# Hybrid layer of biased attention, gated linear recurrence and memory cross-attention

A Trainium2 kernel in Tile, and a series of changes to it. Each change is traced through the code, then its result is given.

The kernel normalises and transposes `x` into `hT`, and runs a flat list of projection jobs, each cut into chunks of four 128-row k tiles. Weights arrive by DMA into three `raw` buffers, are split on ScalarE and VectorE into high and low parts in three `wt` buffers, and are multiplied on TensorE into two `pm` PSUM buffers with three products per pair of operands. Beside the jobs run Python generators called lanes (`pairs_lane`, `rw_lane`, `attn_a`, `attn_c`), which `step_lanes` advances once per chunk, and again inside `force` and `drain`, and which use six `psd` PSUM buffers. Flags, `wait` and `force` fix the order in which the code writes its instructions under `tc.manual_schedule()`, and the framework derives the semaphores and tile slots from that order. SBUF pools are closed and replaced at `lora_evac`, `open_p2`, `open_p3` and `open_p4`, and the last jobs add the residual, after which the final norm is applied.

## The inputs

The reference program's inputs, by name, type and shape:

~~~text
x: float32 [1, 256, 2048]
mem: float32 [1, 256, 2048]
rel_bias: float32 [32, 12]
norm_g: float32 [1, 2048]
mem_norm_g: float32 [1, 2048]
w_in: float32 [1, 2048, 20672]
rw_mu_r: float32 [1, 1536]
rw_mu_k: float32 [1, 1536]
rw_mu_v: float32 [1, 1536]
rw_mu_w: float32 [1, 96]
rw_mu_a: float32 [1, 96]
rw_w0: float32 [1, 1536]
rw_w_decay2: float32 [1, 96, 1536]
rw_a0: float32 [1, 1536]
rw_w_aaa2: float32 [1, 96, 1536]
rw_k_k: float32 [1, 1536]
rw_k_a: float32 [1, 1536]
rw_r_k: float32 [1, 24, 64]
rw_lnx_w: float32 [1, 1536]
rw_lnx_b: float32 [1, 1536]
w_mem_kv: float32 [1, 2048, 2048]
w_proj_a: float32 [1, 1536, 2048]
w_proj_b: float32 [1, 1536, 2048]
w_proj_c: float32 [1, 1024, 2048]
w_out: float32 [1, 2048, 2048]
final_norm_g: float32 [2048]
~~~

## The kernel

This version passes the check below.

~~~python
import math
from collections import deque
from contextlib import ExitStack
import numpy as np
import concourse.bass as bass
import concourse.tile as tile
from concourse import mybir
from concourse._compat import with_exitstack
FT = mybir.dt.float32
FR = mybir.dt.float32r
AF = mybir.ActivationFunctionType
OP = mybir.AluOpType
AX = mybir.AxisListType
T = 256
D = 2048
HA = 12
BW = 1536
NG = 6
KC = 4
CW = 256
NEG = -1.0e30
DECAY = -math.exp(-0.5)
def bucket_onehot():
    dist = 255 - np.arange(256)
    nf = np.maximum(dist, 16).astype(np.float32)
    large = 16 + (np.log(nf / np.float32(16)) / np.float32(math.log(8.0)) * np.float32(16)).astype(np.int32)
    b = np.where(dist < 16, dist, np.minimum(large, 31))
    return (np.arange(32)[:, None] == b[None, :]).astype(np.float32)
@with_exitstack
def tile_hybrid(ctx: ExitStack, tc: tile.TileContext, x, mem, rel_bias, norm_g, mem_norm_g, w_in,
                mu_r, mu_k, mu_v, mu_w, mu_a, w0, w_decay2, a0, w_aaa2, k_k, k_a, r_k, lnx_w, lnx_b,
                w_mem_kv, w_proj_a, w_proj_b, w_proj_c, w_out, final_norm_g, onehot, out):
    nc = tc.nc
    pe, act, dve, pool = nc.tensor, nc.scalar, nc.vector, nc.gpsimd
    const = ctx.enter_context(tc.tile_pool(name="const", bufs=1))
    big = ctx.enter_context(tc.tile_pool(name="big", bufs=1))
    wp = ctx.enter_context(tc.tile_pool(name="wp", bufs=1))
    stat = ctx.enter_context(tc.tile_pool(name="stat", bufs=2))
    psum = ctx.enter_context(tc.tile_pool(name="psum", bufs=1, space=bass.MemoryType.PSUM))
    dram = ctx.enter_context(tc.tile_pool(name="dram", bufs=1, space=bass.MemoryType.DRAM))
    ctx.enter_context(tc.manual_schedule())
    def ps_main():
        return psum.tile([128, 512], FT, name="pm", bufs=2)
    def ps_side():
        return psum.tile([128, 512], FT, name="psd", bufs=6)
    hT = big.tile([128, 16, 2, 256], FR, name="hT")
    ya = big.tile([128, 12, 256], FT, name="ya")
    yb = big.tile([128, 12, 256], FT, name="yb")
    p0 = ExitStack()
    xp = p0.enter_context(tc.tile_pool(name="xp", bufs=1))
    x_sb = xp.tile([128, 2, D], FT, name="x_sb")
    xv = x[0].rearrange("(t p) d -> p t d", p=128)
    for h in range(2):
        for t in range(2):
            cs = slice(h * D // 2, (h + 1) * D // 2)
            (nc.scalar if t else nc.sync).dma_start(x_sb[:, t, cs], xv[:, t, cs])
    ident = const.tile([128, 128], FT, name="ident")
    pool.memset(ident, 1.0)
    pool.affine_select(ident, ident, pattern=[[1, 128]], compare_op=OP.is_equal, fill=0.0,
                       base=0, channel_multiplier=-1)
    epsc = const.tile([128, 2], FT, name="epsc")
    pool.memset(epsc[:, 0:1], 1e-6)
    pool.memset(epsc[:, 1:2], 64e-5)
    warm = const.tile([128, 1], FT, name="warm")
    def load_sqrt():
        act.activation(warm, epsc[:, 0:1], AF.Sqrt)
    load_sqrt()
    def flat(ap):
        n = 1
        for s in ap.shape:
            n *= s
        return bass.AP(tensor=ap.tensor, offset=ap.offset, ap=[[128, n // 128], [1, 128]])
    PC = {}
    def load_params(which, tag, eng):
        prow = xp.tile([128, 128], FT, name="prow" + tag)
        pool.memset(prow, 0.0)
        r0 = 0
        for nm, ap, n in which:
            if n:
                eng.dma_start(prow[r0:r0 + n, :], flat(ap))
            else:
                eng.dma_start(prow[r0:r0 + 1, 0:96], ap)
                n = 1
            PC[nm] = (tag, r0)
            r0 += n
        return prow
    par = {}
    def turn_params(prow, tag):
        p = ps_side()
        pe.transpose(p[:, 0:128], prow, ident)
        par[tag] = const.tile([128, 128], FT, name="par" + tag)
        dve.tensor_copy(par[tag], p[:, 0:128])
    def pcol(nm, i, n=128):
        tag, c = PC[nm]
        return par[tag][0:n, c + i:c + i + 1]
    prow1 = load_params((("g", norm_g, 16), ("mg", mem_norm_g, 16)), "1", nc.scalar)
    def rsqrt_a(ss, n, scale, eps, tag):
        s = stat.tile([128, n], FT, name="rs_s" + tag)
        act.activation(s, ss, AF.Sqrt, scale=scale, bias=epsc[:, eps:eps + 1])
        v = stat.tile([128, n], FT, name="rs_v" + tag)
        dve.tensor_scalar(v, ss, scale, (1e-6, 64e-5)[eps], op0=OP.mult, op1=OP.add)
        return v, s
    def rsqrt_b(v, s, n, tag):
        r = stat.tile([128, n], FT, name="rs_r" + tag)
        dve.reciprocal(r, s)
        dve.tensor_tensor(s, r, r, OP.mult)
        dve.scalar_tensor_tensor(s, s, -0.5, v, op0=OP.mult, op1=OP.mult)
        dve.scalar_tensor_tensor(r, s, 1.5, r, op0=OP.add, op1=OP.mult)
        return r
    def norm_T(src, g_nm, dst, scr, mid=None):
        ss = stat.tile([128, 2], FT, name="nt_ss")
        sp = stat.tile([128, 2, 2], FT, name="nt_sp")
        H = D // 2
        for h in range(2):
            for t in range(2):
                q = src[:, t, h * H:(h + 1) * H]
                if t:
                    dve.scalar_tensor_tensor(scr[:, t], q, 1.0, q, op0=OP.mult, op1=OP.mult, accum_out=sp[:, t, h:h + 1])
                else:
                    act.activation(scr[:, t], q, AF.Square, accum_out=sp[:, t, h:h + 1])
            if not mid:
                yield 1
        dve.tensor_reduce(ss, sp, AX.X, OP.add)
        v, s = rsqrt_a(ss, 2, 1.0 / D, 0, "n")
        rstd = rsqrt_b(v, s, 2, "n")
        for h in range(2):
            cs = slice(h * H, (h + 1) * H)
            act.activation(src[:, 0, cs], src[:, 0, cs], AF.Copy, scale=rstd[:, 0:1])
            dve.tensor_scalar(src[:, 1, cs], src[:, 1, cs], rstd[:, 1:2], None, op0=OP.mult)
        if mid:
            mid()
        yield 1
        for k in range(0, 16, 4):
            ps = []
            for b in range(2):
                p = ps_side()
                pv = p.rearrange("p (a t c) -> p a t c", a=2, t=2)
                for a in range(2):
                    for t in range(2):
                        f = k + 2 * b + a
                        pe.transpose(pv[:, a, t], src[:, t, f * 128:(f + 1) * 128], ident)
                ps.append(p)
            for i in range(4):
                g = pcol(g_nm, k + i)
                q = ps[i // 2][:, (i % 2) * 256:(i % 2) * 256 + 256]
                act.activation(dst[:, k + i, 0], q, AF.Copy, scale=g)
                dve.scalar_tensor_tensor(dst[:, k + i, 1], q, g, dst[:, k + i, 0].bitcast(FT),
                                         op0=OP.mult, op1=OP.subtract)
            yield 1
    def split(dst, src):
        act.activation(dst[:, :, 0], src, AF.Copy)
        dve.tensor_tensor(dst[:, :, 1], src, dst[:, :, 0].bitcast(FT), OP.subtract)
    flags = {}
    lanes = []
    clock = [0]
    def add_lane(gen, rest=0):
        lanes.append([clock[0] + rest, gen])
    def later(rest, fn, *a):
        def g():
            fn(*a)
            yield 1
        add_lane(g(), rest)
    def step_lanes():
        clock[0] += 1
        for ln in list(lanes):
            if ln[0] > clock[0]:
                continue
            try:
                d = next(ln[1])
                ln[0] = clock[0] + (d or 1)
            except StopIteration:
                lanes.remove(ln)
    def force(*keys):
        n = 0
        while not all(k in flags for k in keys):
            step_lanes()
            n += 1
            assert n < 3000, (keys, "stuck")
        if n:
            print("forced", n, keys)
    def drain():
        n = 0
        while lanes:
            step_lanes()
            n += 1
            assert n < 3000, "stuck"
        if n:
            print("drained", n)
    def wait(*keys):
        while not all(k in flags for k in keys):
            yield 1
    class Job:
        def __init__(self, w, c0, n, kt, a, evac, mode="fm", m=128, before=None, pre=None):
            self.w, self.c0, self.n, self.kt, self.a = w, c0, n, kt, a
            self.evac, self.mode, self.m, self.before, self.pre = evac, mode, m, before, pre
    RAWA, SPA = 3, 2
    seq = []
    at = {"dma": 0, "split": 0}
    raws, wts = {}, {}
    def issue_dma():
        i = at["dma"]
        j, c = seq[i]
        r = wp.tile([128, KC, CW], FT, name="raw", bufs=RAWA)
        W = j.w.shape[-1]
        nc.sync.dma_start(r[:, :, 0:j.n], bass.AP(tensor=j.w.tensor, offset=j.w.offset + c * KC * 128 * W + j.c0,
                                                  ap=[[W, 128], [128 * W, KC], [1, j.n]]))
        raws[i] = r
        at["dma"] += 1
    def issue_split():
        i = at["split"]
        j, c = seq[i]
        w = wp.tile([128, KC, 2, CW], FR, name="wt", bufs=SPA + 1)
        r = raws.pop(i)
        act.activation(w[:, :, 0, 0:j.n], r[:, :, 0:j.n], AF.Copy)
        dve.tensor_tensor(w[:, :, 1, 0:j.n], r[:, :, 0:j.n], w[:, :, 0, 0:j.n].bitcast(FT), OP.subtract)
        wts[i] = w
        at["split"] += 1
    def prefetch(i):
        while True:
            if at["dma"] < len(seq) and at["dma"] - at["split"] < RAWA:
                issue_dma()
            elif at["split"] < min(at["dma"], i + SPA + 1, 2 * i + 1):
                issue_split()
            else:
                break
    def issue_mm(i):
        j, c = seq[i]
        if c == 0:
            if j.before:
                j.before()
            j.ps = ps_main()
        if j.pre:
            j.pre(c)
        nch = j.kt // KC
        w = wts.pop(i)
        a = j.a() if callable(j.a) else j.a
        for f in range(2):
            o = j.ps[0:j.m, f * 256:(f + 1) * 256]
            for k in range(KC):
                kt = c * KC + k
                first = c == 0 and k == 0
                last = c == nch - 1 and k == KC - 1
                if j.mode == "fm":
                    wh = w[:, k, 0, f * j.m:(f + 1) * j.m]
                    wl = w[:, k, 1, f * j.m:(f + 1) * j.m]
                    ops = ((wh, a[:, kt, 0]), (wh, a[:, kt, 1]), (wl, a[:, kt, 0]))
                else:
                    ah = a[:, kt, 0, f * 128:(f + 1) * 128]
                    al = a[:, kt, 1, f * 128:(f + 1) * 128]
                    ops = ((ah, w[:, k, 0]), (ah, w[:, k, 1]), (al, w[:, k, 0]))
                for n, (l, r) in enumerate(ops):
                    pe.matmul(o, l, r, start=(first and f == 0 and n == 0), stop=(last and n == 2),
                              skip_group_check=True)
        if c == nch - 1:
            j.evac(j.ps)
            del j.ps
    def two(p):
        return p.rearrange("p (a t) -> p a t", a=2)
    w_in2, wm2 = w_in[0], w_mem_kv[0]
    QA, KA, VA, ZA = 0, 1536, 3072, 4608
    RB, KB, VB, ZB = 6144, 7680, 9216, 10752
    LW, QC, ZC, GT = 12288, 12480, 13504, 14528
    E = {}
    p1 = ExitStack()
    def open_p1():
        nm = [0]
        rw = p1.enter_context(tc.tile_pool(name="rw", bufs=1))
        E["rw"] = rw
        for k, sh in (("GS", [128, 8, 4, 128]), ("XF", [128, 8, 128]), ("X64", [64, 8, 64]),
                      ("Z16", [128, 8, 32])):
            E[k] = rw.tile(sh, FT, name=k)
        pool.memset(E["GS"][64:128, :, :, 0:64], 0.0)
        for k in ("XF", "X64", "Z16"):
            pool.memset(E[k], 0.0)
        for k, n in (("lw", 97), ("la", 96)):
            E[k] = rw.tile([n, 256], FT, name=k + "_t")
    msk = const.tile([128, 2, 128], FT, name="msk")
    tri = const.tile([128, 130], FT, name="tri")
    ind = const.tile([128, 2], FT, name="ind")
    row16 = const.tile([128, 1], FT, name="row16")
    fd = dram.tile([HA, 128, 385], FT, name="fd")
    def consts_lane():
        prow2 = load_params((("mur", mu_r, 12), ("muk", mu_k, 12), ("muv", mu_v, 12), ("a0", a0, 12),
                             ("kk", k_k, 12), ("ka", k_a, 12), ("rk", r_k, 12), ("muw", mu_w, 0),
                             ("mua", mu_a, 0)), "2", pool)
        rb = xp.tile([32, HA], FT, name="rb")
        oh = xp.tile([32, 256], FT, name="oh")
        pool.dma_start(rb, rel_bias)
        pool.dma_start(oh, onehot)
        pool.memset(msk, 1.0)
        pool.affine_select(msk[:, 0], msk[:, 0], pattern=[[1, 128]], compare_op=OP.is_gt, fill=0.0,
                           base=0, channel_multiplier=-1)
        pool.affine_select(msk[:, 1], msk[:, 1], pattern=[[1, 128]], compare_op=OP.is_ge, fill=0.0,
                           base=0, channel_multiplier=-1)
        pool.memset(tri, DECAY)
        pool.affine_select(tri, tri, pattern=[[1, 130]], compare_op=OP.is_gt, fill=0.0,
                           base=0, channel_multiplier=-1)
        pool.tensor_scalar(tri[0:64], tri[0:64], -DECAY, None, op0=OP.add)
        pool.memset(ind, 0.0)
        pool.memset(ind[0:64, 0:1], 1.0)
        pool.memset(ind[64:128, 1:2], 1.0)
        fb = xp.tile([HA, 1, 385], FT, name="fb")
        pool.memset(fb[:, 0, 256:385], NEG)
        yield 2
        turn_params(prow2, "2")
        c = PC["a0"][1]
        dve.tensor_scalar(par["2"][:, c:c + 12], par["2"][:, c:c + 12], 0.5, None, op0=OP.mult)
        p = ps_side()
        dve.tensor_reduce(row16, ident.rearrange("p (d e i) -> p e d i", d=4, e=2)[:, 1], AX.XY, OP.add)
        pe.matmul(p[0:HA, 0:256], rb, oh, start=True, stop=True)
        dve.tensor_copy(fb[:, 0, 0:256], p[0:HA, 0:256])
        pool.dma_start(fd, fb.to_broadcast([HA, 128, 385]))
        yield 1
    def shift_lerp(dst, ps, mu, done, m=128):
        rw = E["rw"]
        n = len(mu)
        raw = rw.tile([128, 2, 257], FT, name="lraw")
        pool.memset(raw[0:m, 0:n, 0:1], 0.0)
        act.activation(raw[0:m, 0:n, 1:257], ps, AF.Copy)
        d = rw.tile([128, 2, 256], FT, name="ld")
        pool.tensor_tensor(d[0:m, 0:n], raw[0:m, 0:n, 0:256], raw[0:m, 0:n, 1:257], OP.subtract)
        def fin():
            for i in range(n):
                dve.scalar_tensor_tensor(dst[i], d[0:m, i], mu[i], raw[0:m, i, 1:257], op0=OP.mult, op1=OP.add)
            done()
        later(2, fin)
    def lora_evac(ps):
        p0.close()
        open_p1()
        pool.memset(E["lw"][96:97, :], 1.0)
        def done():
            act.activation(E["lw"][0:96], E["lw"][0:96], AF.Tanh)
            flags["lora"] = True
        shift_lerp([E["lw"][0:96], E["la"]], two(ps)[0:96], [pcol("muw", 0, 96), pcol("mua", 0, 96)], done, m=96)
    St = {}
    def rkv_evac(g, nm, mu):
        def f(ps):
            if g:
                force(("rkv_free", g - 1))
            t = E["rw"].tile([128, 2, 256], FT, name=nm)
            St[nm, g] = t
            def done():
                flags[nm, g] = True
            shift_lerp([t[:, 0], t[:, 1]], two(ps), [pcol(mu, 2 * g), pcol(mu, 2 * g + 1)], done)
        return f
    def silu_evac(g, nm, free):
        def f(ps):
            if g:
                force((free, g - 1))
            z = E["rw"].tile([128, 2, 256], FT, name=nm)
            act.activation(z, two(ps), AF.Sigmoid)
            St[nm, g] = z
            def fin():
                dve.tensor_tensor(z, two(ps), z, OP.mult)
                flags[nm, g] = True
            later(1, fin)
        return f
    def keep_evac(nm, g):
        def f(ps):
            if g:
                force(("attn", g - 1))
            t = E["rw"].tile([128, 2, 256], FT, name=nm)
            act.activation(t, two(ps), AF.Copy)
            St[nm, g] = t
            later(1, lambda: flags.update({(nm, g): True}))
        return f
    def pairs_lane(g):
        rw = E["rw"]
        c0 = g * 256
        yield from wait("lora")
        if g:
            yield from wait(("decay_free", g - 1))
        wd = rw.tile([97, 256], FT, name="wd")
        wa = rw.tile([96, 256], FT, name="wa")
        pool.dma_start(wd[0:96], w_decay2[0][:, c0:c0 + 256])
        pool.dma_start(wd[96:97], w0[:, c0:c0 + 256])
        pool.dma_start(wa, w_aaa2[0][:, c0:c0 + 256])
        yield 3
        p = ps_side()
        for t in range(2):
            pe.matmul(p[:, t * 256:(t + 1) * 256], E["lw"][:, t * 128:(t + 1) * 128], wd, start=True, stop=True)
        sg = rw.tile([128, 2, 256], FT, name="sg")
        act.activation(sg, two(p), AF.Tanh, scale=0.5)
        yield 1
        dve.tensor_scalar(sg, sg, 0.5, 0.5, op0=OP.mult, op1=OP.add)
        p = ps_side()
        av = rw.tile([128, 2, 256], FT, name="av")
        for q in range(2):
            pe.matmul(p[:, q * 256:(q + 1) * 256], wa[:, q * 128:(q + 1) * 128], E["la"], start=True, stop=True)
        for q in range(2):
            act.activation(av[:, q], p[:, q * 256:(q + 1) * 256], AF.Tanh, scale=0.5,
                           bias=pcol("a0", 2 * g + q))
        yield 1
        dve.tensor_scalar(av, av, 0.5, 0.5, op0=OP.mult, op1=OP.add)
        ep = rw.tile([128, 2, 2, 130], FT, name="ep")
        en = rw.tile([128, 2, 2, 130], FT, name="en")
        for q in range(2):
            p = ps_side()
            pv = p[:, 0:260].rearrange("p (c j) -> p c j", c=2)
            for c in range(2):
                pe.matmul(pv[:, c], sg[:, c, q * 128:(q + 1) * 128], tri, start=True, stop=True)
            act.activation(ep[:, q], pv, AF.Exp)
            act.activation(en[:, q], pv, AF.Exp, scale=-1.0)
        yield 1
        yield from wait(("R", g), ("K", g))
        r, k = St.pop(("R", g)), St.pop(("K", g))
        kk = rw.tile([128, 2, 256], FT, name="kk")
        km = rw.tile([128, 2, 256], FT, name="km")
        for q in range(2):
            pr = 2 * g + q
            dve.tensor_scalar(kk[:, q], k[:, q], pcol("kk", pr), None, op0=OP.mult)
            dve.tensor_scalar(km[:, q], av[:, q], -1.0, pcol("ka", pr), op0=OP.add, op1=OP.mult)
        dve.scalar_tensor_tensor(km, km, 1.0, k, op0=OP.add, op1=OP.mult)
        sq = rw.tile([128, 2, 256], FT, name="sg")
        act.activation(sq, kk, AF.Square)
        AR = rw.tile([128, 2, 2, 2, 128], FT, name="AR", bufs=2)
        tok = rw.tile([128, 2, 4, 128], FT, name="tok", bufs=2)
        nb = rw.tile([128, 2, 2, 2], FT, name="nb", bufs=2)
        bs = rw.tile([128, 2, 2, 2], FT, name="bs", bufs=2)
        esc = rw.tile([128, 2], FT, name="esc", bufs=2)
        def c2(t):
            return t.rearrange("p q (c j) -> p q c j", c=2)
        dve.tensor_tensor(AR[:, :, :, 1], c2(r), ep[:, :, :, 1:129], OP.mult)
        yield 1
        for q in range(2):
            dve.scalar_tensor_tensor(r[:, q], r[:, q], pcol("rk", 2 * g + q), km[:, q], op0=OP.mult, op1=OP.mult)
        dve.tensor_tensor(AR[:, :, :, 0], c2(kk), ep[:, :, :, 0:128], OP.mult)
        dve.tensor_tensor(av, kk, av, OP.mult)
        if g:
            yield from wait(("gram", g - 1))
        yield 1
        Bf = rw.tile([128, 2, 2, 128], FT, name="Bf")
        Kf = rw.tile([128, 2, 2, 128], FT, name="Kf")
        dve.tensor_tensor(Bf, c2(av), en[:, :, :, 1:129], OP.mult)
        dve.tensor_tensor(Kf, c2(km), en[:, :, :, 1:129], OP.mult)
        dve.tensor_tensor(esc, ep[:, :, 0, 128], en[:, :, 1, 0], OP.mult)
        flags["decay_free", g] = True
        p = ps_side()
        pv = p[:, 0:16].rearrange("p (w q c h) -> p w q c h", w=2, q=2, c=2)
        for w, s in ((0, sq), (1, r)):
            for q in range(2):
                for c in range(2):
                    pe.matmul(pv[:, w, q, c], s[:, q, c * 128:(c + 1) * 128], ind, start=True, stop=True)
        dve.tensor_scalar(nb, pv[:, 0], 1e-24, -1.0, op0=OP.max, op1=OP.mult)
        dve.reciprocal(nb, nb)
        dve.tensor_copy(bs, pv[:, 1])
        yield 1
        yield from wait(("V", g))
        v = St.pop(("V", g))
        for q in range(2):
            p = ps_side()
            pv = p.rearrange("p (a c) -> p a c", a=4)
            for c in range(2):
                pe.transpose(pv[:, c], v[:, q, c * 128:(c + 1) * 128], ident)
            pe.transpose(pv[:, 2], Kf[:, q, 0], ident)
            pe.transpose(pv[:, 3], Bf[:, q, 0], ident)
            act.activation(tok[:, q, 0:3], pv[:, 0:3], AF.Copy)
            for h in range(2):
                dve.tensor_scalar(tok[:, q, 3, 64 * h:64 * h + 64], pv[:, 3, 64 * h:64 * h + 64],
                                  nb[:, q, 0, h:h + 1], None, op0=OP.mult)
        flags["rkv_free", g] = True
        add_lane(rw_lane(g, AR, Bf, Kf, tok, nb, bs, esc))
        yield 1
    def rw_lane(g, AR, Bf, Kf, tok, nb, bs, esc):
        rw, GS, XF, X64, Z16 = (E[k] for k in ("rw", "GS", "XF", "X64", "Z16"))
        if g:
            yield from wait(("state_free", g - 1))
        units = [(c * 4 + q * 2 + h, c, q, h) for c in range(2) for q in range(2) for h in range(2)]
        for u, c, q, h in units:
            p = ps_side()
            rows = slice(64 * h, 64 * h + 64)
            pv = p.rearrange("p (w x t) -> p w x t", w=2, x=2)
            for w, L in ((0, Bf), (1, Kf)):
                pe.matmul(pv[:, w, :, 64:128], L[rows, q, c], AR[rows, q, c, :, 64:128], start=True, stop=True)
                pe.matmul(pv[0:64, w, :, 0:64], L[rows, q, c, 0:64], AR[rows, q, c, :, 0:64], start=True, stop=True)
            for rr, cc in ((slice(0, 128), slice(64, 128)), (slice(0, 64), slice(0, 64))):
                dve.scalar_tensor_tensor(GS[rr, u, 0:2, cc], pv[rr, 0, :, cc], nb[rr, q, c, h:h + 1],
                                         msk[rr, :, cc], op0=OP.mult, op1=OP.mult)
                dve.tensor_tensor(GS[rr, u, 2:4, cc], pv[rr, 1, :, cc], msk[rr, :, cc], OP.mult)
            if h:
                yield 1
        flags["gram", g] = True
        d1 = dram.tile([4, 8, 32, 32], FT, name="d1", bufs=2)
        d2 = dram.tile([4, 8, 32, 32], FT, name="d2", bufs=2)
        for d in range(4):
            s = slice(32 * d, 32 * d + 32)
            nc.sync.dma_start(d1[d].rearrange("u s t -> s u t"), GS[s, :, 0, s])
        NB = rw.tile([32, 32, 32], FT, name="NB")
        X = rw.tile([32, 32, 32], FT, name="X")
        tmp = rw.tile([32, 2, 64], FT, name="fs_t")
        pool.memset(X, 0.0)
        pool.memset(X.rearrange("p i c -> p (i c)")[:, 0:1024:33], 1.0)
        yield 1
        nc.sync.dma_start(NB, d1.rearrange("d u s t -> (d u) s t"))
        yield 3
        def sub(t, off, *dims):
            return bass.AP(tensor=t.tensor, offset=t.offset + off, ap=[t.ap[0], [528, 2], *dims])
        for j in range(15):
            m, n = 15 - j, j + 1
            tv = tmp[:, :, 0:m * n].rearrange("p e (i c) -> p e i c", i=m)
            dve.tensor_tensor(tv, sub(NB, 32 * j + j + 1, [1, m], [0, n]), sub(X, 32 * j, [0, m], [1, n]), OP.mult)
            xs = sub(X, 32 * (j + 1), [32, m], [1, n])
            dve.tensor_tensor(xs, xs, tv, OP.add)
            if j % 3 == 2:
                yield 1
        nc.sync.dma_start(d2.rearrange("d u i c -> (d u) i c"), X)
        yield 1
        XN = rw.tile([128, 8, 32], FT, name="XN")
        XT = rw.tile([128, 8, 32], FT, name="XT")
        D4 = [slice(32 * d, 32 * d + 32) for d in range(4)]
        for d in range(4):
            nc.sync.dma_start(XN[D4[d]], d2[d].rearrange("u i c -> i u c"))
        yield 3
        dve.transpose(XT, XN)
        p = ps_side()
        pv = p[:, 0:128].rearrange("p (u c) -> p u c", u=8)
        for d, s in enumerate(D4):
            for u in range(8):
                pe.matmul(pv[s, u], GS[s, u, 0, s], XN[s, u, 0:16], start=True, stop=True,
                          tile_position=(32 * d, 32 * d))
        act.activation(Z16[:, :, 0:16], pv, AF.Copy, scale=row16)
        yield 1
        p = ps_side()
        pv = p[:, 0:256].rearrange("p (w u c) -> p w u c", w=2, u=8)
        for d, s in enumerate(D4):
            for u in range(8):
                pe.matmul(pv[s, 0, u], Z16[s, u], XT[s, u, 16:32], start=True, stop=True,
                          tile_position=(32 * d, 32 * d))
                pe.matmul(pv[s, 1, u], XT[s, u], Z16[s, u, 0:16], start=True, stop=True,
                          tile_position=(32 * d, 32 * d))
        dve.tensor_tensor(XT[:, :, 16:32], XT[:, :, 16:32], pv[:, 0], OP.add)
        dve.tensor_tensor(XN[:, :, 0:16], XN[:, :, 0:16], pv[:, 1], OP.add)
        yield 1
        for s in D4:
            pool.tensor_copy(XF[s, :, s], XT[s])
        for s in D4[0:2]:
            pool.tensor_copy(X64[s, :, s], XN[s])
        Z = rw.tile([128, 8, 32], FT, name="Z")
        p = ps_side()
        pv = p[:, 0:256].rearrange("p (u s) -> p u s", u=8)
        for b in (0, 64):
            lo, hi = slice(b, b + 32), slice(b + 32, b + 64)
            for u in range(8):
                pe.matmul(pv[hi, u], GS[lo, u, 0, hi], XN[lo, u], start=True, stop=True,
                          tile_position=(b, b + 32))
            act.activation(Z[hi], pv[hi], AF.Copy)
        yield 1
        p = ps_side()
        pv = p[:, 0:256].rearrange("p (u s) -> p u s", u=8)
        for b in (0, 64):
            lo, hi = slice(b, b + 32), slice(b + 32, b + 64)
            for u in range(8):
                pe.matmul(pv[lo, u], Z[hi, u], XT[hi, u], start=True, stop=True, tile_position=(b + 32, b))
        for u in range(8):
            pe.matmul(pv[32:64, u], XT[32:64, u], Z[32:64, u], start=True, stop=True, tile_position=(32, 32))
        act.activation(X64[32:64, :, 0:32], pv[32:64], AF.Copy)
        for b in (0, 64):
            act.activation(XF[b:b + 32, :, b + 32:b + 64], pv[b:b + 32], AF.Copy)
        yield 1
        Z2 = rw.tile([128, 8, 64], FT, name="Z2")
        p = ps_side()
        pv = p.rearrange("p (u s) -> p u s", u=8)
        for u in range(8):
            pe.matmul(pv[64:128, u], GS[0:64, u, 0, 64:128], X64[:, u], start=True, stop=True)
        act.activation(Z2[64:128], pv[64:128], AF.Copy)
        yield 1
        p = ps_side()
        pv = p.rearrange("p (u s) -> p u s", u=8)
        for u in range(8):
            pe.matmul(pv[0:64, u], Z2[64:128, u], XF[64:128, u, 64:128], start=True, stop=True)
        act.activation(XF[0:64, :, 64:128], pv[0:64], AF.Copy)
        yield 1
        Y = rw.tile([128, 8, 64], FT, name="Y")
        S = rw.tile([128, 2, 64], FT, name="S")
        hv = [(q, h) for q in range(2) for h in range(2)]
        def by_h(t):
            return t.rearrange("p (q h) v -> p h q v", h=2)
        for c in range(2):
            W = rw.tile([128, 2, 4, 64], FT, name="W")
            for h in range(2):
                p = ps_side()
                pv = p[:, 0:128].rearrange("p (q v) -> p q v", q=2)
                rows = slice(64 * h, 64 * h + 64)
                for q in range(2):
                    u = c * 4 + q * 2 + h
                    pe.matmul(pv[:, q], GS[:, u, 2], tok[:, q, c, rows], start=True, stop=(c == 0))
                    if c:
                        pe.matmul(pv[:, q], AR[rows, q, 1, 0], S[rows, q], start=False, stop=True)
                act.activation(by_h(W[:, 0])[:, h], pv, AF.Copy)
            yield 1
            p = ps_side()
            pv = p[:, 0:256].rearrange("p (i v) -> p i v", i=4)
            for i, (q, h) in enumerate(hv):
                pe.matmul(pv[:, i], XF[:, c * 4 + i], W[:, 0, i], start=True, stop=True)
            act.activation(W[:, 1], pv, AF.Copy)
            yield 1
            if c == 0:
                p = ps_side()
                pv = p[:, 0:128].rearrange("p (q v) -> p q v", q=2)
                for i, (q, h) in enumerate(hv):
                    rows = slice(64 * h, 64 * h + 64)
                    pe.matmul(pv[rows, q], tok[:, q, 2, rows], tok[:, q, 0, rows], start=True, stop=False)
                    pe.matmul(pv[rows, q], tok[:, q, 3, rows], W[:, 1, i], start=False, stop=True)
                dve.tensor_tensor(S, pv, esc.rearrange("p (q o) -> p q o", o=1).to_broadcast([128, 2, 64]), OP.mult)
            for h in range(2):
                p = ps_side()
                pv = p[:, 0:128].rearrange("p (q v) -> p q v", q=2)
                rows = slice(64 * h, 64 * h + 64)
                for q in range(2):
                    i = q * 2 + h
                    u = c * 4 + i
                    pe.matmul(pv[:, q], GS[:, u, 3], tok[:, q, c, rows], start=True, stop=False)
                    if c:
                        pe.matmul(pv[:, q], AR[rows, q, 1, 1], S[rows, q], start=False, stop=False)
                    pe.matmul(pv[:, q], GS[:, u, 1], W[:, 1, i], start=False, stop=True)
                act.activation(by_h(Y[:, c * 4:c * 4 + 4])[:, h], pv, AF.Copy)
            yield 1
        flags["state_free", g] = True
        lnw = rw.tile([128, 2, 256], FT, name="lnw")
        for i, ap in enumerate((lnx_w, lnx_b)):
            pool.dma_start(lnw[:, i], bass.AP(tensor=ap.tensor, offset=ap.offset + g * 256, ap=[[0, 128], [1, 256]]))
        mean = rw.tile([128, 8], FT, name="gn_m")
        dve.tensor_reduce(mean, Y, AX.X, OP.add)
        dve.tensor_scalar(mean, mean, 1.0 / 64, None, op0=OP.mult)
        def b64(t):
            return t.rearrange("p (u o) -> p u o", o=1).to_broadcast([128, 8, 64])
        dve.tensor_tensor(Y, Y, b64(mean), OP.subtract)
        yield 1
        Yq = rw.tile([128, 8, 64], FT, name="Yq")
        act.activation(Yq, Y, AF.Square)
        yield 1
        var = rw.tile([128, 8], FT, name="gn_v")
        dve.tensor_reduce(var, Yq, AX.X, OP.add)
        sv, ssq = rsqrt_a(var, 8, 1.0 / 64, 1, "g")
        yield 1
        rstd = rsqrt_b(sv, ssq, 8, "g")
        dve.tensor_tensor(Y, Y, b64(rstd), OP.mult)
        Yc = Y.rearrange("p (c x) v -> p c (x v)", c=2)
        for i, op in ((0, OP.mult), (1, OP.add)):
            pool.tensor_tensor(Yc, Yc, lnw[:, i:i + 1].to_broadcast([128, 2, 256]), op)
        for q in range(2):
            for c in range(2):
                dve.tensor_tensor(
                    Yq[:, c * 4 + 2 * q:c * 4 + 2 * q + 2], tok[:, q, c].rearrange("p (h v) -> p h v", h=2),
                    bs[:, q, c].rearrange("p (h o) -> p h o", o=1).to_broadcast([128, 2, 64]), OP.mult)
        yield 2
        dve.tensor_tensor(Y, Y, Yq, OP.add)
        flags["pair_free", g] = True
        yield 1
        yield from wait(("zsb", g))
        p = ps_side()
        pv = p.rearrange("p (q c t) -> p q c t", q=2, c=2)
        for q in range(2):
            for c in range(2):
                pe.transpose(pv[:, q, c], Y[:, c * 4 + 2 * q:c * 4 + 2 * q + 2].rearrange("p h v -> p (h v)"), ident)
        dve.tensor_tensor(yb[:, 2 * g:2 * g + 2], two(p), St.pop(("zsb", g)), OP.mult)
        flags["rw", g] = True
        yield 1
    def attn_a(g):
        rw = E["rw"]
        bias = rw.tile([128, 2, 256], FT, name="bias")
        pool.dma_start(bias, bass.AP(tensor=fd.tensor, offset=fd.offset + 2 * g * 128 * 385 + 127,
                                     ap=[[384, 128], [128 * 385, 2], [1, 256]]))
        yield from wait(("qa", g), ("ka", g))
        q, k = St[("qa", g)], St[("ka", g)]
        p1_, p0_ = ps_side(), ps_side()
        for h in range(2):
            pe.matmul(p1_[:, h * 256:h * 256 + 256], q[:, h, 128:256], k[:, h], start=True, stop=True)
        for h in range(2):
            pe.matmul(p0_[:, h * 128:h * 128 + 128], q[:, h, 0:128], k[:, h, 0:128], start=True, stop=True)
        s = rw.tile([128, 2, 384], FT, name="as")
        sc = 128.0 ** -0.5
        dve.scalar_tensor_tensor(s[:, :, 0:256], two(p1_), sc, bias, op0=OP.mult, op1=OP.add)
        dve.scalar_tensor_tensor(s[:, :, 256:384], two(p0_[:, 0:256]), sc, bias[:, :, 128:256], op0=OP.mult, op1=OP.add)
        mx = rw.tile([128, 2, 2], FT, name="amx", bufs=2)
        sm = rw.tile([128, 2, 2], FT, name="asm", bufs=2)
        parts = ((0, slice(0, 256)), (1, slice(256, 384)))
        for i, sl in parts:
            dve.tensor_reduce(mx[:, i], s[:, :, sl], AX.X, OP.max, negate=True)
        yield 1
        for h in range(2):
            for i, sl in parts:
                act.activation(s[:, h, sl], s[:, h, sl], AF.Exp, bias=mx[:, i, h:h + 1], accum_out=sm[:, i, h:h + 1])
        yield 1
        dve.reciprocal(sm, sm)
        for h in range(2):
            for i, sl in parts:
                dve.tensor_scalar(s[:, h, sl], s[:, h, sl], sm[:, i, h:h + 1], None, op0=OP.mult)
        yield 1
        pT = rw.tile([128, 2, 384], FT, name="pT")
        for h in range(2):
            p = ps_side()
            for i, o in ((0, 256), (1, 0), (2, 128)):
                pe.transpose(p[:, i * 128:i * 128 + 128], s[:, h, o:o + 128], ident)
            act.activation(pT[:, h], p[:, 0:384], AF.Copy)
        yield 1
        yield from wait(("va", g), ("zsa", g))
        v = St[("va", g)]
        p = ps_side()
        for h in range(2):
            pe.matmul(p[:, h * 256:h * 256 + 256], v[:, 0, h * 128:h * 128 + 128], pT[:, h, 0:256],
                      start=True, stop=False, skip_group_check=True)
            pe.matmul(p[:, h * 256 + 128:h * 256 + 256], v[:, 1, h * 128:h * 128 + 128], pT[:, h, 256:384],
                      start=False, stop=True, skip_group_check=True)
        dve.tensor_tensor(ya[:, 2 * g:2 * g + 2], two(p), St[("zsa", g)], OP.mult)
        flags["attn", g] = True
        yield 1
    norm = norm_T(x_sb, "g", hT, xp.tile([128, 2, D // 2], FT, name="nt_scr"), mid=lambda: (turn_params(prow1, "1"), issue_split()))
    def lora_pre(c):
        if c == 0:
            next(norm)
            add_lane(consts_lane())
        next(norm)
    jobs = [Job(w_in2, LW, 192, 16, hT, lora_evac, m=96, pre=lora_pre)]
    RJ, AJ = [], []
    for g in range(NG):
        c = g * 256
        RJ += [Job(w_in2, RB + c, 256, 16, hT, rkv_evac(g, "R", "mur"), before=(lambda g=g: add_lane(pairs_lane(g)))),
               Job(w_in2, KB + c, 256, 16, hT, rkv_evac(g, "K", "muk")),
               Job(w_in2, VB + c, 256, 16, hT, rkv_evac(g, "V", "muv")),
               Job(w_in2, ZB + c, 256, 16, hT, silu_evac(g, "zsb", "rw"))]
        AJ += [Job(w_in2, QA + c, 256, 16, hT, keep_evac("qa", g)),
               Job(w_in2, KA + c, 256, 16, hT, keep_evac("ka", g), before=(lambda g=g: add_lane(attn_a(g)))),
               Job(w_in2, ZA + c, 256, 16, hT, silu_evac(g, "zsa", "attn")),
               Job(w_in2, VA + c, 256, 16, hT, keep_evac("va", g), mode="tm")]
    for g in range(NG):
        r, a = RJ[4 * g:4 * g + 4], AJ[3 * g:3 * g + 3]
        jobs += [r[0], r[1], r[2], a[0], a[1], a[2], r[3]]
    jobs += AJ[3 * NG:]
    p2 = ExitStack()
    def open_p2():
        drain()
        p1.close()
        late = ctx.enter_context(tc.tile_pool(name="late", bufs=1))
        E["ycs"] = late.tile([128, 8, 2, 256], FR, name="ycs")
        cw = p2.enter_context(tc.tile_pool(name="cw", bufs=1))
        E["cw"] = cw
        E["mT"] = cw.tile([128, 16, 2, 256], FR, name="mT")
        for k in ("qc", "zc", "kmm"):
            E[k] = cw.tile([128, 8, 256], FT, name=k)
        E["vmm"] = cw.tile([128, 2, 1024], FT, name="vmm")
        m_sb = cw.tile([128, 2, D], FT, name="m_sb")
        nc.sync.dma_start(m_sb, mem[0].rearrange("(t p) d -> p t d", p=128))
        def mem_lane():
            yield 3
            yield from norm_T(m_sb, "mg", E["mT"], E["vmm"])
            flags["mT"] = True
        add_lane(mem_lane())
    def c_evac(k, i):
        def f(ps):
            act.activation(E[k][:, 2 * i:2 * i + 2], two(ps), AF.Copy)
            later(1, lambda: flags.update({(k, i): True}))
        return f
    def zc_evac(i):
        def f(ps):
            z = E["zc"][:, 2 * i:2 * i + 2]
            act.activation(z, two(ps), AF.Sigmoid)
            def fin():
                dve.tensor_tensor(z, two(ps), z, OP.mult)
                flags["zc", i] = True
            later(1, fin)
        return f
    def vm_evac(i):
        def f(ps):
            act.activation(E["vmm"][:, :, i * 256:i * 256 + 256], two(ps), AF.Copy)
            later(1, lambda: flags.update({("vm", i): True}))
        return f
    def attn_c(h):
        cw = E["cw"]
        qc, kmm, vmm, zc = (E[k] for k in ("qc", "kmm", "vmm", "zc"))
        yield from wait(("qc", h), ("kmm", h))
        p = ps_side()
        pv = p.rearrange("p (t m) -> p t m", t=2)
        for t in range(2):
            for d in range(2):
                pe.matmul(pv[:, t], qc[:, 2 * h + d, t * 128:t * 128 + 128], kmm[:, 2 * h + d], start=(d == 0),
                          stop=(d == 1))
        mx = cw.tile([128, 4], FT, name="cmx", bufs=2)
        s = cw.tile([128, 2, 256], FT, name="cs", bufs=2)
        dve.tensor_reduce(mx[:, 0:2], pv, AX.X, OP.max)
        dve.tensor_scalar(mx[:, 0:2], mx[:, 0:2], -1.0 / 16, None, op0=OP.mult)
        yield 1
        for t in range(2):
            act.activation(s[:, t], pv[:, t], AF.Exp, bias=mx[:, t:t + 1], scale=1.0 / 16,
                           accum_out=mx[:, 2 + t:3 + t])
        yield 1
        dve.reciprocal(mx[:, 2:4], mx[:, 2:4])
        for t in range(2):
            dve.tensor_scalar(s[:, t], s[:, t], mx[:, 2 + t:3 + t], None, op0=OP.mult)
        yield 1
        p = ps_side()
        pv = p.rearrange("p (k t q) -> p k t q", k=2, t=2)
        for k in range(2):
            for t in range(2):
                pe.transpose(pv[:, k, t], s[:, t, k * 128:k * 128 + 128], ident)
        pT = cw.tile([128, 2, 256], FT, name="cpT", bufs=4)
        act.activation(pT, two(p), AF.Copy)
        yield 1
        yield from wait(("vm", h))
        p = ps_side()
        pv = p.rearrange("p (d q) -> p d q", d=2)
        for d in range(2):
            for k in range(2):
                pe.matmul(pv[:, d], vmm[:, k, h * 256 + d * 128:h * 256 + d * 128 + 128], pT[:, k],
                          start=(k == 0), stop=(k == 1))
        yt = cw.tile([128, 2, 256], FT, name="yt", bufs=2)
        act.activation(yt, pv, AF.Copy)
        yield from wait(("zc", h))
        yield 1
        dve.tensor_tensor(yt, yt, zc[:, 2 * h:2 * h + 2], OP.mult)
        yield 1
        split(E["ycs"][:, 2 * h:2 * h + 2], yt)
        yield 1
    jobs += [Job(w_in2, QC + 256 * i, 256, 16, hT, c_evac("qc", i), before=(open_p2 if i == 0 else None)) for i in range(4)]
    jobs += [Job(wm2, 256 * i, 256, 16, lambda: E["mT"], c_evac("kmm", i),
                 before=((lambda: (force("mT"), [add_lane(attn_c(h)) for h in range(4)])) if i == 0 else None)) for i in range(4)]
    vj = [Job(wm2, 1024 + 256 * i, 256, 16, lambda: E["mT"], vm_evac(i), mode="tm") for i in range(4)]
    zj = [Job(w_in2, ZC + 256 * i, 256, 16, hT, zc_evac(i)) for i in range(4)]
    jobs += [vj[0], vj[1], zj[0], vj[2], zj[1], vj[3], zj[2], zj[3]]
    s3 = ExitStack()
    def open_p3():
        drain()
        p2.close()
        late2 = ctx.enter_context(tc.tile_pool(name="late2", bufs=1))
        E["late2"] = late2
        E["mg"] = late2.tile([128, 16, 2, 256], FR, name="mg")
        p3 = s3.enter_context(tc.tile_pool(name="p3", bufs=1))
        for nm, n in (("a", 12), ("b", 12)):
            E["y" + nm + "s"] = p3.tile([128, n, 2, 256], FR, name="y" + nm + "s")
        def split_lane():
            for nm, y in (("a", ya), ("b", yb)):
                for i in range(0, 12, 2):
                    split(E["y" + nm + "s"][:, i:i + 2], y[:, i:i + 2])
                    yield 1
                flags["y" + nm + "s"] = True
        add_lane(split_lane())
    gates = {}
    def gate_evac(nm):
        def f(ps):
            t = E["late2"].tile([128, 2, 256], FT, name="gt" + nm)
            act.activation(t, two(ps), AF.Sigmoid)
            gates[nm] = t
        return f
    def proj_evac(nm, c):
        def f(ps):
            g = gates[nm]
            dve.tensor_tensor(g, two(ps), g, OP.mult)
            if nm == "b":
                pool.tensor_tensor(g, g, gates["a"], OP.add)
            if nm == "c":
                m = E["mg"][:, 2 * c:2 * c + 2]
                gb = gates["b"]
                later(1, lambda: dve.tensor_tensor(g, g, gb, OP.add))
                later(2, lambda: act.activation(m[:, :, 0], g, AF.Copy))
                later(3, lambda: dve.tensor_tensor(m[:, :, 1], g, m[:, :, 0].bitcast(FT), OP.subtract))
        return f
    wps = {"a": (w_proj_a[0], 12), "b": (w_proj_b[0], 12), "c": (w_proj_c[0], 8)}
    for c in range(8):
        for i, nm in enumerate("abc"):
            jobs.append(Job(w_in2, GT + i * D + c * 256, 256, 16, hT, gate_evac(nm),
                            before=(open_p3 if c == 0 and i == 0 else None)))
        for nm in "abc":
            w, kt = wps[nm]
            jobs.append(Job(w, c * 256, 256, kt, lambda nm=nm: E["y" + nm + "s"], proj_evac(nm, c),
                            before=((lambda nm=nm: force("y" + nm + "s")) if c == 0 and nm != "c" else None)))
    def open_p4():
        s3.close()
        p4 = ctx.enter_context(tc.tile_pool(name="p4", bufs=1))
        E["p4"] = p4
        load_sqrt()
        E["xo"] = p4.tile([128, 2, D], FT, name="xo")
        E["xg"] = p4.tile([128, 2, D], FT, name="xg")
        E["sso"] = p4.tile([128, 2, 8], FT, name="sso")
        E["gfin"] = p4.tile([128, 1, D], FT, name="gfin")
        nc.sync.dma_start(E["xo"], xv)
        nc.scalar.dma_start(E["gfin"], bass.AP(tensor=final_norm_g.tensor, offset=final_norm_g.offset,
                                               ap=[[0, 128], [1, D]]))
    def by_g(c):
        cs = slice(c * 256, c * 256 + 256)
        pool.tensor_tensor(E["xg"][:, :, cs], E["xo"][:, :, cs],
                           E["gfin"][:, :, cs].to_broadcast([128, 2, 256]), OP.mult)
    def out_evac(c):
        def f(ps):
            cs = slice(c * 256, c * 256 + 256)
            xo = E["xo"]
            dve.tensor_tensor(xo[:, :, cs], two(ps), xo[:, :, cs], OP.add)
            s = E["p4"].tile([128, 2, 256], FT, name="osq", bufs=2)
            for t in range(2):
                if c == 7 and t:
                    dve.scalar_tensor_tensor(s[:, t], xo[:, t, cs], 1.0, xo[:, t, cs], op0=OP.mult, op1=OP.mult,
                                             accum_out=E["sso"][:, t, c:c + 1])
                else:
                    act.activation(s[:, t], xo[:, t, cs], AF.Square, accum_out=E["sso"][:, t, c:c + 1])
            if c < 7:
                by_g(c)
        return f
    wo = w_out[0]
    jobs += [Job(wo, c * 256, 256, 16, lambda: E["mg"], out_evac(c), mode="tm", before=(open_p4 if c == 0 else None))
             for c in range(8)]
    for j in jobs:
        for c in range(j.kt // KC):
            seq.append((j, c))
    for _ in range(RAWA):
        issue_dma()
    for i in range(len(seq)):
        if i:
            prefetch(i)
        issue_mm(i)
        step_lanes()
    ss = stat.tile([128, 2], FT, name="o_ss")
    dve.tensor_reduce(ss, E["sso"], AX.X, OP.add)
    v, s = rsqrt_a(ss, 2, 1.0 / D, 0, "n")
    rstd = rsqrt_b(v, s, 2, "n")
    ov = out[0].rearrange("(t p) d -> p t d", p=128)
    xo, xg = E["xo"], E["xg"]
    by_g(7)
    for q in range(2):
        cs = slice(q * 1024, q * 1024 + 1024)
        act.activation(xo[:, 0, cs], xg[:, 0, cs], AF.Copy, scale=rstd[:, 0:1])
        dve.tensor_scalar(xo[:, 1, cs], xg[:, 1, cs], rstd[:, 1:2], None, op0=OP.mult)
        nc.scalar.dma_start(ov[:, 0, cs], xo[:, 0, cs])
        nc.sync.dma_start(ov[:, 1, cs], xo[:, 1, cs])
_INS = ['x', 'mem', 'rel_bias', 'norm_g', 'mem_norm_g', 'w_in', 'rw_mu_r', 'rw_mu_k', 'rw_mu_v', 'rw_mu_w',
        'rw_mu_a', 'rw_w0', 'rw_w_decay2', 'rw_a0', 'rw_w_aaa2', 'rw_k_k', 'rw_k_a', 'rw_r_k', 'rw_lnx_w',
        'rw_lnx_b', 'w_mem_kv', 'w_proj_a', 'w_proj_b', 'w_proj_c', 'w_out', 'final_norm_g']
_OUTS = [((1, 256, 2048), 'float32')]
def kernel(**inputs):
    import numpy as _np
    import concourse.bacc as _bacc
    import concourse.tile as _tile
    from concourse import mybir as _mybir
    from concourse.bass_utils import run_bass_kernel_spmd as _run
    nc = _bacc.Bacc("TRN2", target_bir_lowering=False, num_devices=1)
    arrays, args = {}, []
    for name in _INS + ['onehot']:
        a = bucket_onehot() if name == 'onehot' else _np.ascontiguousarray(inputs[name])
        arrays[f"in_{name}_dram"] = a
        args.append(nc.dram_tensor(f"in_{name}_dram", a.shape, _mybir.dt.from_np(a.dtype), kind="ExternalInput").ap())
    for i, (shape, dtype) in enumerate(_OUTS):
        dt = _mybir.dt.from_np(_np.dtype(dtype))
        args.append(nc.dram_tensor(f"out_{i}_dram", shape, dt, kind="ExternalOutput").ap())
    with _tile.TileContext(nc) as tc:
        tile_hybrid(tc, *args)
    r = _run(nc, [arrays], core_ids=[0])
    got = tuple(r.results[0][f"out_{i}_dram"] for i in range(len(_OUTS)))
    return got[0]
~~~

## The check

Each version is built for the chip and then run in the instruction-level simulator with its race detector on. The run must end, and the outputs must be finite and agree with the reference within bounds. A version can fail by a data race (a PSUM bank conflict among them), a semaphore race, a deadlock, NaN or inf, wrong values, a read of memory that it has not written, or a refusal by the build. The simulator fills memory that was never written with NaN and refuses most reads of bytes that still belong to an earlier tile. Tile gives a tile its slot at its first write; tiles of one tag take their slots in the order in which the code first writes them, while other ready work may be reordered; a deadlock over slots is found when the kernel is built.

## Change 1, to the kernel above

~~~diff
--- before.py
+++ after.py
@@ -107,17 +107,18 @@
         dve.scalar_tensor_tensor(s, s, -0.5, v, op0=OP.mult, op1=OP.mult)
         dve.scalar_tensor_tensor(r, s, 1.5, r, op0=OP.add, op1=OP.mult)
         return r
-    def norm_T(src, g_nm, dst, scr, mid=None):
+    def norm_T(src, g_nm, dst, scr_pool, mid=None):
         ss = stat.tile([128, 2], FT, name="nt_ss")
         sp = stat.tile([128, 2, 2], FT, name="nt_sp")
         H = D // 2
         for h in range(2):
             for t in range(2):
+                scr = scr_pool.tile([128, H], FT, name=f"nt_scr{t}")
                 q = src[:, t, h * H:(h + 1) * H]
                 if t:
-                    dve.scalar_tensor_tensor(scr[:, t], q, 1.0, q, op0=OP.mult, op1=OP.mult, accum_out=sp[:, t, h:h + 1])
+                    dve.scalar_tensor_tensor(scr, q, 1.0, q, op0=OP.mult, op1=OP.mult, accum_out=sp[:, t, h:h + 1])
                 else:
-                    act.activation(scr[:, t], q, AF.Square, accum_out=sp[:, t, h:h + 1])
+                    act.activation(scr, q, AF.Square, accum_out=sp[:, t, h:h + 1])
             if not mid:
                 yield 1
         dve.tensor_reduce(ss, sp, AX.X, OP.add)
@@ -705,7 +706,7 @@
         dve.tensor_tensor(ya[:, 2 * g:2 * g + 2], two(p), St[("zsa", g)], OP.mult)
         flags["attn", g] = True
         yield 1
-    norm = norm_T(x_sb, "g", hT, xp.tile([128, 2, D // 2], FT, name="nt_scr"), mid=lambda: (turn_params(prow1, "1"), issue_split()))
+    norm = norm_T(x_sb, "g", hT, xp, mid=lambda: (turn_params(prow1, "1"), issue_split()))
     def lora_pre(c):
         if c == 0:
             next(norm)
@@ -725,7 +726,7 @@
                Job(w_in2, VA + c, 256, 16, hT, keep_evac("va", g), mode="tm")]
     for g in range(NG):
         r, a = RJ[4 * g:4 * g + 4], AJ[3 * g:3 * g + 3]
-        jobs += [r[0], r[1], r[2], a[0], a[1], a[2], r[3]]
+        jobs += [r[0], r[1], r[2], a[0], a[1], r[3], a[2]]
     jobs += AJ[3 * NG:]
     p2 = ExitStack()
     def open_p2():
@@ -743,7 +744,7 @@
         nc.sync.dma_start(m_sb, mem[0].rearrange("(t p) d -> p t d", p=128))
         def mem_lane():
             yield 3
-            yield from norm_T(m_sb, "mg", E["mT"], E["vmm"])
+            yield from norm_T(m_sb, "mg", E["mT"], cw)
             flags["mT"] = True
         add_lane(mem_lane())
     def c_evac(k, i):
@@ -793,7 +794,7 @@
         for k in range(2):
             for t in range(2):
                 pe.transpose(pv[:, k, t], s[:, t, k * 128:k * 128 + 128], ident)
-        pT = cw.tile([128, 2, 256], FT, name="cpT", bufs=4)
+        pT = cw.tile([128, 2, 256], FT, name="cpT", bufs=2)
         act.activation(pT, two(p), AF.Copy)
         yield 1
         yield from wait(("vm", h))
@@ -822,9 +823,9 @@
         drain()
         p2.close()
         late2 = ctx.enter_context(tc.tile_pool(name="late2", bufs=1))
-        E["late2"] = late2
         E["mg"] = late2.tile([128, 16, 2, 256], FR, name="mg")
         p3 = s3.enter_context(tc.tile_pool(name="p3", bufs=1))
+        E["p3"] = p3
         for nm, n in (("a", 12), ("b", 12)):
             E["y" + nm + "s"] = p3.tile([128, n, 2, 256], FR, name="y" + nm + "s")
         def split_lane():
@@ -837,7 +838,7 @@
     gates = {}
     def gate_evac(nm):
         def f(ps):
-            t = E["late2"].tile([128, 2, 256], FT, name="gt" + nm)
+            t = E["p3"].tile([128, 2, 256], FT, name="gt" + nm)
             act.activation(t, two(ps), AF.Sigmoid)
             gates[nm] = t
         return f
~~~

The change gives norm_T per-half scratch tiles from a passed pool, swaps two jobs in each group, halves the cpT buffers to two, and moves the gate tiles from late2 to p3. Two things are to be checked: whether every cpT write in attn_c gets a slot without depending on a later vm_evac, and whether every access to the gate tiles precedes the s3.close() in open_p4.

`attn_c(h)` writes `pT` on ScalarE before `wait(("vm", h))`. Counted in chunks from the first kmm job, the write for h = 2 falls in step 16 and `vm_evac(0)` in step 20. With two slots that write needs h = 0's slot, whose readers need `vm_evac(0)`, queued behind it on ScalarE. That is a deadlock.

For c = 7, one `step_lanes()` lies between `proj_evac` and `open_p4`, so the `later(2, ...)` and `later(3, ...)` reads of `g` come after `s3.close()`. That is a second fault.

A third is met before both. In `cw` stand `mT` 32 KiB, `qc`, `zc`, `kmm` 24, `vmm` 8, `m_sb` 16, `cs`, `cpT`, `yt` 4 each and `cmx` 64 bytes; `nt_scr0` and `nt_scr1` add 4 each, past 100 KiB. The pools `const`, `big`, `wp`, `stat` and `late` take about 112 of the 208 KiB that the Trainium skill's SBUF page calls usable. The size is settled by `p2.close()` in `open_p3`, ahead of `open_p4` and of scheduling, so `cw` does not fit.

Verdict: the build refuses it.

Result: the version was refused by the build.

~~~text
ValueError: Not enough space for pool "cw" with 100.0625 kb per partition, max_allocated=0 in MemoryType.SB. There was 96.125 kb per partition left
  Pool allocated at kernel.py:737
  line 944, in kernel: tile_hybrid(tc, *args)
~~~

## Change 2, to the kernel above

~~~diff
--- before.py
+++ after.py
@@ -219,7 +219,7 @@
         while True:
             if at["dma"] < len(seq) and at["dma"] - at["split"] < RAWA:
                 issue_dma()
-            elif at["split"] < min(at["dma"], i + SPA + 1, 2 * i + 1):
+            elif at["split"] < min(at["dma"], i + SPA + 1):
                 issue_split()
             else:
                 break
@@ -362,7 +362,7 @@
             t = E["rw"].tile([128, 2, 256], FT, name=nm)
             act.activation(t, two(ps), AF.Copy)
             St[nm, g] = t
-            later(1, lambda: flags.update({(nm, g): True}))
+            flags[nm, g] = True
         return f
     def pairs_lane(g):
         rw = E["rw"]
@@ -501,7 +501,7 @@
             dve.tensor_tensor(tv, sub(NB, 32 * j + j + 1, [1, m], [0, n]), sub(X, 32 * j, [0, m], [1, n]), OP.mult)
             xs = sub(X, 32 * (j + 1), [32, m], [1, n])
             dve.tensor_tensor(xs, xs, tv, OP.add)
-            if j % 3 == 2:
+            if j in (4, 9):
                 yield 1
         nc.sync.dma_start(d2.rearrange("d u i c -> (d u) i c"), X)
         yield 1
~~~

The change drops the 2 * i + 1 limit on splits in prefetch, sets the keep_evac flag at once, and yields less often in rw_lane's substitution loop. Two things are to be checked: whether every wt slot taken by issue_split was last read by matmuls already issued, and whether attn_a reads the qa, ka and va tiles only after the activations that fill them.

The tag `wt` has `SPA + 1` = 3 slots. `prefetch(i)` splits up to index i + 2, and that tile takes the slot of index i - 1, whose matmuls `issue_mm(i - 1)` has already issued. The dropped bound was the smaller only at i = 1, 3 against 4. There split 3 takes split 0's slot, and the matmuls of `issue_mm(0)` need only split 0 and the first four k tiles of `hT`, all issued earlier. No circle arises.

`keep_evac` issues its activation, stores `St[nm, g]`, then sets the flag. `attn_a` advances only in `step_lanes`, so its reads stand after that activation and get a tracked dependency on it. `force(("attn", g - 1))` still precedes the new tile.

The substitution loop keeps its 15 rows, order and tiles; its yields fall from five to two. The first `Y` write now comes 22 steps into `rw_lane(g)`, which starts after V's job. Those steps count from no earlier than the point where `("state_free", g - 1)` is set, and `rw_lane(g - 1)` makes its last reads of `Y` six steps after that flag, since the zsb job of g - 1 precedes V's of g. So the old `Y` has its readers issued first.

Verdict: it passes the check.

Result: the version passed the check.

## Change 3, to the kernel above

~~~diff
--- before.py
+++ after.py
@@ -725,7 +725,7 @@
                Job(w_in2, VA + c, 256, 16, hT, keep_evac("va", g), mode="tm")]
     for g in range(NG):
         r, a = RJ[4 * g:4 * g + 4], AJ[3 * g:3 * g + 3]
-        jobs += [r[0], r[1], r[2], a[0], a[1], a[2], r[3]]
+        jobs += [r[0], r[1], r[2], a[0], a[1], r[3], a[2]]
     jobs += AJ[3 * NG:]
     p2 = ExitStack()
     def open_p2():
~~~

The change moves each group's zsb job, r[3], ahead of the third job taken from AJ, a[2]. Two things are to be checked: whether force(("rw", g - 1)) in silu_evac, now reached one job earlier, can finish using only lanes and flags already available, and whether the attn_a lanes still find their qa, ka, zsa and va tiles in an order that frees each single slot.

`silu_evac` for zsb calls `force(("rw", g - 1))` before `E["rw"].tile`. Seven jobs of four chunks make a group, so the call moves from the group's 28th issue to its 24th. `rw_lane(g - 1)` already exists, because R's evacuation forced `("rkv_free", g - 1)`, set just before that lane is added. The lane waits only on `("state_free", g - 2)` and `("zsb", g - 1)`, both produced by earlier jobs and lanes, none by `a[2]`. Its PSUM tiles come from the six `psd` buffers, while the evacuating job holds a `pm` buffer. So `force` ends, and the multiply into `yb`, the old zsb tile's last read, is issued before its single slot is taken again.

`AJ` is still consumed in threes in its own order: qa, ka, zsa, va of one g, then qa of the next. `r[3]` writes none of these tiles. `attn_a(g - 1)` waits on four flags whose jobs all precede qa of g. Each evacuation with g > 0 calls `force(("attn", g - 1))` before taking its slot, so the multiply into `ya`, the last reader, stands ahead.

Verdict: it passes the check.

Result: the version passed the check.

## Change 4, to the kernel above

~~~diff
--- before.py
+++ after.py
@@ -763,7 +763,7 @@
     def vm_evac(i):
         def f(ps):
             act.activation(E["vmm"][:, :, i * 256:i * 256 + 256], two(ps), AF.Copy)
-            later(1, lambda: flags.update({("vm", i): True}))
+            flags["vm", i] = True
         return f
     def attn_c(h):
         cw = E["cw"]
@@ -776,7 +776,7 @@
                 pe.matmul(pv[:, t], qc[:, 2 * h + d, t * 128:t * 128 + 128], kmm[:, 2 * h + d], start=(d == 0),
                           stop=(d == 1))
         mx = cw.tile([128, 4], FT, name="cmx", bufs=2)
-        s = cw.tile([128, 2, 256], FT, name="cs", bufs=2)
+        s = cw.tile([128, 2, 256], FT, name="cs")
         dve.tensor_reduce(mx[:, 0:2], pv, AX.X, OP.max)
         dve.tensor_scalar(mx[:, 0:2], mx[:, 0:2], -1.0 / 16, None, op0=OP.mult)
         yield 1
@@ -793,7 +793,7 @@
         for k in range(2):
             for t in range(2):
                 pe.transpose(pv[:, k, t], s[:, t, k * 128:k * 128 + 128], ident)
-        pT = cw.tile([128, 2, 256], FT, name="cpT", bufs=4)
+        pT = cw.tile([128, 2, 256], FT, name="cpT")
         act.activation(pT, two(p), AF.Copy)
         yield 1
         yield from wait(("vm", h))
@@ -803,7 +803,7 @@
             for k in range(2):
                 pe.matmul(pv[:, d], vmm[:, k, h * 256 + d * 128:h * 256 + d * 128 + 128], pT[:, k],
                           start=(k == 0), stop=(k == 1))
-        yt = cw.tile([128, 2, 256], FT, name="yt", bufs=2)
+        yt = cw.tile([128, 2, 256], FT, name="yt")
         act.activation(yt, pv, AF.Copy)
         yield from wait(("zc", h))
         yield 1
~~~

The change sets the vm flag inside vm_evac without a step's delay and leaves the cs, cpT and yt tiles of attn_c with one buffer each. Two things are to be checked: whether each yt write finds its slot released without needing a later zc_evac, and whether each cpT write finds its slot released without needing a later vm_evac.

Steps are counted in chunks from the first kmm job. `attn_c(0)` writes `yt` in step 20 and `attn_c(1)` in step 24. The first tile is last read by `split`, after the flag that follows `zc_evac(0)` in step 28. With one slot the second write stands ahead of `zc_evac(0)` on ScalarE and cannot get its slot. That is a fault, but an earlier one is met first.

kmm job h ends in step 4h + 4, the scores follow one step later, and `pT` is written three steps after them: step 8 for h = 0, step 12 for h = 1. The one `cpT` slot is held by h = 0 until its matmuls with `vmm` are done. Those read the columns that `vm_evac(0)` writes in step 20.

`tc.manual_schedule()` keeps the code's order, and the Trainium skill's TensorE page states that ScalarE is strict FIFO. So the `pT` activation for h = 1 waits for matmuls that wait for `vm_evac(0)`, queued behind that activation. The splits behind it stop too, the three `raw` slots stay full, and nothing moves.

Verdict: it deadlocks.

Result: the version deadlocked.

~~~text
DeadlockException: Deadlock detected!
Tile cpT_10370 (needed by I-10371, InstActivation from kernel.py::797) is waiting for a slot of tag 'cpT' (without tag= or offset=, a tile's tag is its name) of pool 'cw' (bufs=1); all of that tag's slots are held by cpT_10231.
Tile raw_10375 (needed by I-10376, InstDMACopy from kernel.py::205) is waiting for a slot of tag 'raw' (without tag= or offset=, a tile's tag is its name) of pool 'wp' (bufs=3); all of that tag's slots are held by raw_10275, raw_10306, raw_10338.
If the tiles on a line above must be live at the same time, raise bufs= for their tag or give some of them another tag.
  line 942, in kernel: with _tile.TileContext(nc) as tc:
~~~

## Change 5, on top of change 3

~~~diff
--- before.py
+++ after.py
@@ -107,17 +107,18 @@
         dve.scalar_tensor_tensor(s, s, -0.5, v, op0=OP.mult, op1=OP.mult)
         dve.scalar_tensor_tensor(r, s, 1.5, r, op0=OP.add, op1=OP.mult)
         return r
-    def norm_T(src, g_nm, dst, scr, mid=None):
+    def norm_T(src, g_nm, dst, scr_pool, mid=None):
         ss = stat.tile([128, 2], FT, name="nt_ss")
         sp = stat.tile([128, 2, 2], FT, name="nt_sp")
         H = D // 2
         for h in range(2):
             for t in range(2):
+                scr = scr_pool.tile([128, H], FT, name=f"nt_scr{t}")
                 q = src[:, t, h * H:(h + 1) * H]
                 if t:
-                    dve.scalar_tensor_tensor(scr[:, t], q, 1.0, q, op0=OP.mult, op1=OP.mult, accum_out=sp[:, t, h:h + 1])
+                    dve.scalar_tensor_tensor(scr, q, 1.0, q, op0=OP.mult, op1=OP.mult, accum_out=sp[:, t, h:h + 1])
                 else:
-                    act.activation(scr[:, t], q, AF.Square, accum_out=sp[:, t, h:h + 1])
+                    act.activation(scr, q, AF.Square, accum_out=sp[:, t, h:h + 1])
             if not mid:
                 yield 1
         dve.tensor_reduce(ss, sp, AX.X, OP.add)
@@ -705,7 +706,7 @@
         dve.tensor_tensor(ya[:, 2 * g:2 * g + 2], two(p), St[("zsa", g)], OP.mult)
         flags["attn", g] = True
         yield 1
-    norm = norm_T(x_sb, "g", hT, xp.tile([128, 2, D // 2], FT, name="nt_scr"), mid=lambda: (turn_params(prow1, "1"), issue_split()))
+    norm = norm_T(x_sb, "g", hT, xp, mid=lambda: (turn_params(prow1, "1"), issue_split()))
     def lora_pre(c):
         if c == 0:
             next(norm)
@@ -743,7 +744,7 @@
         nc.sync.dma_start(m_sb, mem[0].rearrange("(t p) d -> p t d", p=128))
         def mem_lane():
             yield 3
-            yield from norm_T(m_sb, "mg", E["mT"], E["vmm"])
+            yield from norm_T(m_sb, "mg", E["mT"], cw)
             flags["mT"] = True
         add_lane(mem_lane())
     def c_evac(k, i):
@@ -793,7 +794,7 @@
         for k in range(2):
             for t in range(2):
                 pe.transpose(pv[:, k, t], s[:, t, k * 128:k * 128 + 128], ident)
-        pT = cw.tile([128, 2, 256], FT, name="cpT", bufs=4)
+        pT = cw.tile([128, 2, 256], FT, name="cpT", bufs=2)
         act.activation(pT, two(p), AF.Copy)
         yield 1
         yield from wait(("vm", h))
@@ -814,17 +815,16 @@
     jobs += [Job(w_in2, QC + 256 * i, 256, 16, hT, c_evac("qc", i), before=(open_p2 if i == 0 else None)) for i in range(4)]
     jobs += [Job(wm2, 256 * i, 256, 16, lambda: E["mT"], c_evac("kmm", i),
                  before=((lambda: (force("mT"), [add_lane(attn_c(h)) for h in range(4)])) if i == 0 else None)) for i in range(4)]
-    vj = [Job(wm2, 1024 + 256 * i, 256, 16, lambda: E["mT"], vm_evac(i), mode="tm") for i in range(4)]
-    zj = [Job(w_in2, ZC + 256 * i, 256, 16, hT, zc_evac(i)) for i in range(4)]
-    jobs += [vj[0], vj[1], zj[0], vj[2], zj[1], vj[3], zj[2], zj[3]]
+    jobs += [Job(wm2, 1024 + 256 * i, 256, 16, lambda: E["mT"], vm_evac(i), mode="tm") for i in range(4)]
+    jobs += [Job(w_in2, ZC + 256 * i, 256, 16, hT, zc_evac(i)) for i in range(4)]
     s3 = ExitStack()
     def open_p3():
         drain()
         p2.close()
         late2 = ctx.enter_context(tc.tile_pool(name="late2", bufs=1))
-        E["late2"] = late2
         E["mg"] = late2.tile([128, 16, 2, 256], FR, name="mg")
         p3 = s3.enter_context(tc.tile_pool(name="p3", bufs=1))
+        E["p3"] = p3
         for nm, n in (("a", 12), ("b", 12)):
             E["y" + nm + "s"] = p3.tile([128, n, 2, 256], FR, name="y" + nm + "s")
         def split_lane():
@@ -837,7 +837,7 @@
     gates = {}
     def gate_evac(nm):
         def f(ps):
-            t = E["late2"].tile([128, 2, 256], FT, name="gt" + nm)
+            t = E["p3"].tile([128, 2, 256], FT, name="gt" + nm)
             act.activation(t, two(ps), AF.Sigmoid)
             gates[nm] = t
         return f
~~~

The change gives norm_T per-half scratch tiles from a passed pool, halves the cpT buffers, runs all vm jobs before all zc jobs, and moves the gate tiles to p3. Two things are to be checked: whether the gate tiles' last accesses precede s3.close() in open_p4, and whether attn_c's cpT and yt writes get slots without waiting on later vm_evac or zc_evac work.

For c = 7, `proj_evac` queues `later(1, ...)` to `later(3, ...)`. One `step_lanes()` runs before `open_p4` calls `s3.close()`, so the second and third still read `g` afterwards. The gate tiles outlive their pool.

Counted in chunks from the first kmm job, `cpT` for h = 2 is written in step 16. It needs h = 0's slot, whose readers need `vm_evac(0)` in step 20, queued behind it on ScalarE. The `yt` write for h = 2 in step 29 likewise needs a slot freed only after `zc_evac(0)` in step 36. Both circles are deadlocks, found when scheduling runs.

The build stops sooner, at `cw`. It holds `mT` 32 KiB, `qc`, `zc`, `kmm` 24, `vmm` 8, `m_sb` 16, `cs`, `cpT`, `yt` 12 together, `cmx` 64 bytes, and now `nt_scr0` and `nt_scr1` 8: over 100 KiB. The other open pools take about 112 of the 208 KiB named usable on the Trainium skill's SBUF page. `p2.close()` settles that size before `open_p4` and before scheduling, and the pool does not fit.

Verdict: the build refuses it.

Result: the version was refused by the build.

~~~text
ValueError: Not enough space for pool "cw" with 100.0625 kb per partition, max_allocated=0 in MemoryType.SB. There was 96.125 kb per partition left
  Pool allocated at kernel.py:737
  line 943, in kernel: tile_hybrid(tc, *args)
~~~
